# A change to a kernel

A Trainium2 kernel in raw Bass. Each change is traced through the code before it is run; then its result is given, and at the end why.

## The inputs

From the reference program:

~~~python
D_MODEL = 1024
BATCH = 1
SEQ = 2048
DEPTH = 1
HEAD_DIM = 64
N_HEADS_A = 8
N_HEADS_B = 8
WIDTH_A = N_HEADS_A * HEAD_DIM
WIDTH_B = N_HEADS_B * HEAD_DIM
MIX_WIDTH = WIDTH_A + WIDTH_B
IN_SIZES = (WIDTH_A, WIDTH_A, WIDTH_A, WIDTH_B, WIDTH_B, WIDTH_B, MIX_WIDTH)
IN_COLS = sum(IN_SIZES)
DILATED_CONFIGS = ((128, 1), (512, 4), (2048, 16))
BLK = 128
N_BUCKETS = 32
MAX_DISTANCE = 2048
LN_EPS = 1e-5
DEEPNORM_ALPHA = (2.0 * DEPTH) ** 0.25
DEEPNORM_BETA = (8.0 * DEPTH) ** -0.25
kernel_name = "hybrid_dilated_stickbreaking_deepnorm"
_drawn_inputs = setup_inputs
def setup_inputs(seed: int = 0) -> dict:
    key = jax.random.key(seed)
    ks = jax.random.split(key, 10)
    x = jax.random.normal(ks[0], (BATCH, SEQ, D_MODEL), jnp.float32)
    ln0_g = 1.0 + 0.02 * jax.random.normal(ks[1], (D_MODEL,), jnp.float32)
    ln0_b = 0.02 * jax.random.normal(ks[2], (D_MODEL,), jnp.float32)
    col_scale = np.ones((IN_COLS,), np.float32)
    offs = np.concatenate([[0], np.cumsum(IN_SIZES)])
    col_scale[offs[2]:offs[3]] = DEEPNORM_BETA
    col_scale[offs[5]:offs[6]] = DEEPNORM_BETA
    w_in = (jax.random.normal(ks[3], (DEPTH, D_MODEL, IN_COLS), jnp.float32)
            * (D_MODEL ** -0.5) * jnp.asarray(col_scale))
    w_out = (jax.random.normal(ks[4], (DEPTH, MIX_WIDTH, D_MODEL), jnp.float32)
             * (MIX_WIDTH ** -0.5) * DEEPNORM_BETA)
    b_out = 0.02 * jax.random.normal(ks[5], (DEPTH, D_MODEL), jnp.float32)
    ln_g = 1.0 + 0.02 * jax.random.normal(ks[6], (DEPTH, D_MODEL), jnp.float32)
    ln_b = 0.02 * jax.random.normal(ks[7], (DEPTH, D_MODEL), jnp.float32)
    rel_bias = 0.5 * jax.random.normal(ks[8], (N_BUCKETS, N_HEADS_A), jnp.float32)
    return {"x": x, "ln0_g": ln0_g, "ln0_b": ln0_b, "w_in": w_in, "w_out": w_out,
            "b_out": b_out, "ln_g": ln_g, "ln_b": ln_b, "rel_bias": rel_bias}
def setup_inputs(seed=0):
    import zlib
    import numpy as np
    out = dict(_drawn_inputs(seed))
    spreads = {}
    factors = {'ln0_b': 2.73, 'b_out': 3.228, 'ln_g': 2.74, 'ln_b': 2.868, 'rel_bias': 8.0}
    for name, (base, spread) in spreads.items():
        noise = np.random.default_rng([zlib.crc32(name.encode()), seed]).standard_normal(out[name].shape)
        drawn = base * np.exp(spread * noise) if base else spread * noise
        out[name] = __import__('jax').numpy.asarray(drawn.astype(out[name].dtype))
    for name, factor in factors.items():
        out[name] = (out[name] * factor).astype(out[name].dtype)
    return out
~~~

## The kernel

This version passes the check below. Parts that the changes do not touch are left out, as marked.

~~~python
from contextlib import ExitStack
import numpy as np
import concourse.bass as bass
from concourse import mybir
F32 = mybir.dt.float32
F32R = mybir.dt.float32r
ALU = mybir.AluOpType
ACT = mybir.ActivationFunctionType
T = 2048
D = 1024
DH = 64
HEADS = 8
WIDTH = HEADS * DH
IN_COLS = 6 * WIDTH + 2 * WIDTH
GATE_COL = 6 * WIDTH
P = 128
KD = D // P
TB = T // P
CH = 512
NCH = T // CH
QB = CH // P
DILATIONS = (1, 4, 16)
BAND = 128
N_BUCKETS = 32
MAX_DISTANCE = 2048
TOE = 3 * P
MASKED = -1e30
EPS = 1e-5
ALPHA = 2.0 ** 0.25
SCALE = DH ** -0.5
ROW = DH + 2
def at(it, per_turn, n):
    return it * per_turn + n
def behind(it, before, s, steps, lag):
    if s >= lag:
        return (it, s - lag) if s - lag < steps else None
    return None if before is None else (before, s - lag + steps)
# ... lines 38 to 57 left out
def block_selector():
    sel = np.zeros((QB, CH), np.float32)
    for b in range(QB):
        sel[b, b * P:(b + 1) * P] = 1.0
    return sel
def stick_mask():
    m = np.zeros((P, CH), np.float32)
    for q in range(P):
        m[q, CH - P + q:] = 1.0
    return m
class Memory:
    def __init__(self, nc, stack):
        self.nc, self.stack = nc, stack
        self.semaphores = []
    def sb(self, name, shape, dtype=F32):
        return self.stack.enter_context(self.nc.sbuf_tensor(name, shape, dtype))
    def ps(self, name, shape=(P, CH)):
        return self.stack.enter_context(self.nc.psum_tensor(name, list(shape), F32))
    def ring(self, name, n, shape, dtype=F32):
        return [self.sb(f"{name}{i}", shape, dtype) for i in range(n)]
    def banks(self, name, n):
        return [self.ps(f"{name}{i}") for i in range(n)]
    def sems(self, name, n):
        return [self.sem(f"{name}{i}") for i in range(n)]
    def sem(self, name):
        self.semaphores.append(self.stack.enter_context(self.nc.semaphore(name)))
        return self.semaphores[-1]
SEGMENTS = (("qk", 3 * WIDTH, 2 * WIDTH, 8), ("vb", 5 * WIDTH, 0, 4), ("va", 2 * WIDTH, 0, 4),
            ("gate", GATE_COL + WIDTH, WIDTH, 4), ("qk", 0, 0, 8), ("gate", GATE_COL, 0, 4))
TILES = [(kind, row + P * j, j) for kind, _, row, tiles in SEGMENTS for j in range(tiles)]
W_TILES = 20
A_TILES = len(TILES) - W_TILES
def front_phase(nc, block, x, w_tiles, ln_g, ln_b, rel_bias, onehot, toe_d, qk_hi_d, qk_lo_d, gate_d, va_d, dv_d,
                vend_d, wa_d, h_d, toe_moves, ident, mv, rstd, h_hi, h_lo):
    toe_sent, toe_spread, toe_stored = toe_moves
    LEAD = 3
    STEPS = NCH * KD
    TAKEN_AT = (1, 3, 5)
    X_SLOTS, W_SLOTS, ST_SLOTS, ACC_SLOTS, T_SLOTS, V_SLOTS = 8, 3, 2, 4, 2, 2
    GROUPS = [(t, ch) for ch in range(NCH) for t in range(LEAD)]
    GROUPS += [(t, ch) for t in range(LEAD, W_TILES) for ch in range(NCH)]
    MAIN = LEAD * NCH
    A_AT, A_SLOTS = (36, 38, 40, 42, 44, 46, 66, 68, 70, 72, 74, 76), 4
    H_FIRST = 26
    LEFT = 2
    KIND = [TILES[t][0] for t, _ in GROUPS]
    V_INDEX = {}
    for n, kind in enumerate(KIND):
        if kind in ("vb", "va"):
            V_INDEX[n] = len(V_INDEX)
    V_GROUPS = list(V_INDEX)
    STORES = {"qk": 2, "gate": 1, "vb": 1, "va": 6}
    VB_FIRST = next(n for n, kind in enumerate(KIND) if kind == "vb")
    VB_LAST = max(n for n, kind in enumerate(KIND) if kind == "vb")
    def stored_by(n):
        return 16 * sum(STORES[KIND[i]] for i in range(n % ST_SLOTS, n + 1, ST_SLOTS))
    def of_kind(n, kinds):
        return sum(k in kinds for k in KIND[:n + 1])
    with ExitStack() as stack:
        m = Memory(nc, stack)
        x_sb = m.ring("x_sb", X_SLOTS, [P, D])
        stats = m.ring("stats", 2, [P, 12])
        neg_half = m.sb("neg_half", [P, 1])
        shift = m.sb("shift", [P, QB])
        g_col = m.sb("g_col", [P, KD])
        b_col = m.sb("b_col", [P, KD])
        rb = m.sb("rb", [N_BUCKETS + 1, HEADS])
        w_raw = m.sb("w_raw", [P, KD, P])
        w_hi = m.ring("w_hi", W_SLOTS, [P, KD, P], F32R)
        w_lo = m.ring("w_lo", W_SLOTS, [P, KD, P], F32R)
        st = m.ring("st", ST_SLOTS, [P, 2 * CH])
        vt = m.ring("vt", 2, [P, CH + 2])
        tin = m.ring("tin", 2, [P, CH])
        vend = m.sb("vend", [P, 4, 2, TB])
        vend_t = m.sb("vend_t", [2 * TB, CH])
        tp = m.banks("ln_tp", T_SLOTS)
        acc = m.banks("proj", ACC_SLOTS)
        vtp = m.banks("vtp", V_SLOTS)
        toe_ps = (vtp[0], vtp[1], tp[0])
        first_acc = acc + vtp
        x_loaded = m.sems("x_loaded", X_SLOTS)
        col_loaded, toe_loaded = m.sem("col_loaded"), m.sem("toe_loaded")
        ident_step, rb_set = m.sem("ident_step"), m.sem("rb_set")
        stats_done, mv_done, var_done, rstd_done = (m.sem("stats_done"), m.sem("mv_done"), m.sem("var_done"),
                                                    m.sem("rstd_done"))
        xh_done, tp_done = m.sem("xh_done"), m.sem("tp_done")
        shift_step, shift_done, x_first_done = m.sem("shift_step"), m.sem("shift_done"), m.sem("x_first_done")
        full_done, hi_done, lo_done = m.sem("h_full_done"), m.sem("h_hi_done"), m.sem("h_lo_done")
        toe_mm, toe_out = m.sem("toe_mm"), m.sem("toe_out")
        toe_row_d = nc.dram_tensor("toe_row_d", [3, HEADS, TOE], F32)
        w_first_loaded = m.sems("w_first_loaded", LEAD)
        wa_loaded, wa_stored = m.sems("wa_raw_loaded", A_SLOTS), m.sems("wa_stored", A_SLOTS)
        wa_hi_done, wa_split, h_stored = m.sem("wa_hi_done"), m.sem("wa_split"), m.sem("h_stored")
        w_loaded, w_hi_done, w_split = m.sem("w_loaded"), m.sem("w_hi_done"), m.sem("w_split")
        proj_done = m.sem("proj_done")
        first_done, second_done = m.sem("first_done"), m.sem("second_done")
        vt_done, tin_done, vtp_done = m.sem("vt_done"), m.sem("tin_done"), m.sem("vtp_done")
        vend_hi, vend_done, vend_tp, vend_copied = (m.sem("vend_hi"), m.sem("vend_done"), m.sem("vend_tp"),
                                                    m.sem("vend_copied"))
        vend_stored = m.sem("vend_stored")
        st_stored = m.sems("st_stored", ST_SLOTS)
        def w_slot(t):
            return t % W_SLOTS
        def acc_of(n):
            return first_acc[n % len(first_acc)] if n < MAIN else acc[n % ACC_SLOTS]
        def held_by(n):
            if n < MAIN:
                return n - len(first_acc) if n >= len(first_acc) else None
            if n < MAIN + ACC_SLOTS:
                return max(i for i in range(MAIN) if i % len(first_acc) == n % ACC_SLOTS)
            return n - ACC_SLOTS
        def wa_slot(a, part):
            return x_sb[2 * (a % A_SLOTS) + part][:].rearrange("p (k c) -> p k c", k=KD)
        def raw_of(t):
            if 0 < t < LEAD:
                return x_sb[X_SLOTS - LEAD + t][:].rearrange("p (k c) -> p k c", k=KD)
            return w_raw[:]
        def store(sp, n):
            t, ch = GROUPS[n]
            kind, row, j = TILES[t]
            cols = slice(ch * CH, (ch + 1) * CH)
            sp.wait_ge(second_done, n + 1)
            done = st_stored[n % ST_SLOTS]
            hi, lo = st[n % ST_SLOTS][:, 0:CH], st[n % ST_SLOTS][:, CH:2 * CH]
            if kind == "qk":
                sp.dma_start(qk_hi_d[row:row + P, cols], hi).then_inc(done, 16)
                sp.dma_start(qk_lo_d[row:row + P, cols], lo).then_inc(done, 16)
            elif kind == "gate":
                sp.dma_start(gate_d[row:row + P, cols], lo).then_inc(done, 16)
            elif kind == "vb":
# ... lines 188 to 196 left out
        def close(sp):
            for n in range(len(GROUPS) - LEFT, len(GROUPS)):
                store(sp, n)
# ... lines 200 to 208 left out
            def load_x(n):
                if n >= X_SLOTS:
                    sp.wait_ge(tp_done, KD * ((n - X_SLOTS) // QB + 1))
                sp.dma_start(x_sb[n % X_SLOTS][:], x[n * P:(n + 1) * P, :]) \
                    .then_inc(x_loaded[n % X_SLOTS], 16)
            def load_w(t):
                if t >= LEAD:
                    sp.wait_ge(w_split, t)
                done = w_first_loaded[t] if t < LEAD else w_loaded
                sp.dma_start(raw_of(t), w_tiles[t]).then_inc(done, 16)
            def load_wa(a):
                if a == 0:
                    sp.wait_ge(toe_stored, 16 * 12)
                if a >= A_SLOTS:
                    sp.wait_ge(wa_stored[a % A_SLOTS], 32 * (a // A_SLOTS))
                sp.dma_start(wa_slot(a, 0), w_tiles[W_TILES + a]).then_inc(wa_loaded[a % A_SLOTS], 16)
            def store_wa(a):
                sp.wait_ge(wa_split, a + 1)
                for part in range(2):
                    sp.dma_start(wa_d[a, part], wa_slot(a, 1 - part)).then_inc(wa_stored[a % A_SLOTS], 16)
            def store_h(i):
                sp.wait_ge(lo_done, STEPS)
                for part, h in enumerate((h_hi, h_lo)):
                    sp.dma_start(h_d[i, part], h[2 + i][:].bitcast(F32)).then_inc(h_stored, 16)
# ... lines 233 to 278 left out
        def _(pool):
# ... lines 280 to 305 left out
            PAIRED = [(c, h) for c in range(3) for h in range(0, HEADS, 2)]
# ... lines 307 to 438 left out
            def norm_first(n):
                act.wait_ge(shift_done, n + 1)
                act.activation(x_sb[n][:], x_sb[n][:], ACT.Identity, scale=rstd[:, n:n + 1], bias=shift[:, n:n + 1]) \
                    .then_inc(x_first_done, 1)
# ... lines 443 to 490 left out
            def normalise(n):
                dve.wait_ge(rstd_done, n + 1)
                dve.tensor_scalar(x_sb[n % X_SLOTS][:], x_sb[n % X_SLOTS][:], mv[:, n, 0:1],
                                  rstd[:, n:n + 1], ALU.subtract, ALU.mult).then_inc(xh_done, 1)
            def low_w(t):
                dve.wait_ge(w_hi_done, t + 1)
                dve.tensor_tensor(w_lo[w_slot(t)][:], raw_of(t), w_hi[w_slot(t)][:].bitcast(F32),
                                  ALU.subtract).then_inc(w_split, 1)
            def low_h(s):
                g, k = divmod(s, KD)
                dve.wait_ge(hi_done, s + 1)
                dve.tensor_tensor(h_lo[g][:, k, :], tp[s % T_SLOTS][:], h_hi[g][:, k, :].bitcast(F32),
                                  ALU.subtract).then_inc(lo_done, 1)
# ... lines 504 to 587 left out
    def __init__(self, close, stored, banks, results, values):
        self.close, self.stored = close, stored
        self.banks, self.results = banks, results
        self.values = values
class HeadTiles:
    QK_LOADS = 5
    FIRST_LOADS = 2 * QK_LOADS
    def __init__(self, nc, stack, h_hi, h_lo, h_last):
        m = Memory(nc, stack)
        hi, lo = h_hi[:].rearrange("p k c -> p (k c)"), h_lo[:].rearrange("p k c -> p (k c)")
        last = h_last[:].rearrange("p k c -> p (k c)")
# ... lines 599 to 604 left out
        self.first_loaded, self.zeros_set = m.sem("a_first_loaded"), m.sem("a_q_zeros_set")
    def add_odd(self, nc, stack):
        m = Memory(nc, stack)
        for tiles, name in ((self.k_both, "k_both"), (self.q_hi2, "q_hi2"), (self.q_lo0, "q_lo0")):
            tiles.append(m.sb(name, [P, T], F32R)[:])
    def add_ordered(self, nc, stack):
        m = Memory(nc, stack)
        self.k_res = {1: m.sb("k_res4", [P, T], F32R)}
        self.q_hi_res[1] = m.sb("q_hi_res4", [P, T], F32R)
        self.q_lo_res[1] = m.sb("q_lo_res4", [P, T], F32R)
    def set_zeros(self, pool, q_lo):
        pool.memset(q_lo[DH:P, :].bitcast(F32), 0.0).then_inc(self.zeros_set, 1)
# ... lines 617 to 626 left out
        for tile, half, src, row in ((self.k_both, 0, qk_hi_d, k), (self.k_both, DH, qk_lo_d, k),
                                     (self.q_hi2, 0, qk_hi_d, q), (self.q_hi2, DH, qk_hi_d, q),
                                     (self.q_lo0, 0, qk_lo_d, q)):
            sp.dma_start(tile[par][half:half + DH, cols].bitcast(F32), src[bass.ds(row, DH), cols]) \
                .then_inc(loaded, 16)
    def load_bias(self, sp, toe_d, head, par):
        for c in range(3):
            flat = toe_d[c, bass.ds(head, 1), :, :].rearrange("o a b -> o (a b)")
            band = flat[:, P - 1:P - 1 + P * (TOE - 1)].rearrange("o (i u) -> (o i) u", u=TOE - 1)
            sp.dma_start(self.bias[par][:, c, :], band[:, 0:2 * P]).then_inc(self.bias_loaded[par], 16)
def stick_phase(nc, block, front, heads, a_stored, y_stored, h_hi, h_lo, wa_d, h_d, qk_hi_d, qk_lo_d, gate_d, dv_d, vend_d,
                toe_d, selector, mask, ident, y_d):
    QB_STEPS = NCH * (NCH + 1) // 2 * QB
    UNITS = [(h, g, c) for h in range(HEADS) for g in range(NCH) for c in range(g, -1, -1)]
    STEPS = len(UNITS) * QB
    GROUPS = HEADS * NCH
    LAST = [QB * n + QB - 1 for n, (h, g, c) in enumerate(UNITS) if c == 0]
    TRANSPOSE_LAG, HIGH_LAG, LOW_LAG, VALUES_LAG = 8, 8, 8, 11
    W_SLOTS, W_IN, Z_SLOTS, T_SLOTS, PART_SLOTS, Q_SLOTS = 12, 4, 2, 2, 4, 3
    Q_ROW, K_ROW = 2 * WIDTH, 3 * WIDTH
    A_GROUPS = A_TILES * NCH
    A_STEPS = A_GROUPS * KD * 3
    FIRST = KD * 3
    H_PIECES = 4
    def keys(n):
        (h, g, c), i = UNITS[n // QB], n % QB
        return P * (i + 1) if c == g else CH
    def first_block(n):
        (h, g, c), j = UNITS[n // QB], n % QB
        return j if c == g else 0
    def deal():
        vector = [0.11 + 0.00225 * keys(n) + (0.06 + 0.001 * (CH - P * first_block(n))) for n in range(STEPS)]
        tensor = [0.00091 * keys(n) + 0.00132 * (CH - P * first_block(n)) for n in range(STEPS)]
        low, high = 0.5, 4.0
        for _ in range(50):
            mid = (low + high) / 2
            if sum(max(mid * v - t, 0.0) for v, t in zip(vector, tensor)) < (A_STEPS - FIRST) * 0.227:
                low = mid
            else:
                high = mid
        done, out = 0.227 * FIRST, []
        for v, t in zip(vector, tensor):
            done += max(high * v - t, 0.0)
            out.append(min(A_STEPS, int(done / 0.227 + 0.5)))
        out[-1] = A_STEPS
        return out
    DEALT = deal()
    A_END = [next(s for s in range(STEPS) if DEALT[s] >= (a + 1) * KD * 3) for a in range(A_GROUPS)]
    FIRST_FREE = next(n for n in range(GROUPS) if LAST[n] > A_END[A_TILES * (NCH - 1) - 1])
    def a_group(a):
        kind, row, _ = TILES[W_TILES + a % A_TILES]
        return kind, row, a // A_TILES
    A_STORES = [2 if a_group(a)[0] == "qk" else 1 for a in range(A_GROUPS)]
    def a_stored_by(a):
        return 16 * sum(A_STORES[a % 2:a + 1:2])
    with ExitStack() as stack:
        m = Memory(nc, stack)
        w = m.ring("w", W_IN, [P, CH])
        W = m.ring("W", W_SLOTS, [P, CH])
        gate = m.ring("gate", 2, [DH, CH])
        v_end = m.ring("v_end", 2, [QB, NCH, 2 * DH], F32R)
        sel = m.sb("sel", [QB, CH], F32R)
        m.sb("gap_values", [P, 464])
        dv = m.ring("dv", 2, [P, TB, 2 * DH], F32R)
        zeros = m.sb("zeros", [P, CH])
        m.sb("gap_weights", [P, 560])
        wa_hi, wa_lo, q_hi2, q_lo0, k_both = [], [], [], [], []
        for slot in range(2):
            wa_hi.append(m.sb(f"wa_hi{slot}", [P, KD, P], F32R))
            wa_lo.append(m.sb(f"wa_lo{slot}", [P, KD, P], F32R))
        k_both.append(m.sb("kb_both0", [P, T], F32R))
        for slot in range(Q_SLOTS):
            q_hi2.append(m.sb(f"qb_hi2{slot}", [P, CH], F32R))
            q_lo0.append(m.sb(f"qb_lo0{slot}", [P, CH], F32R))
        k_both.append(m.sb("kb_both1", [P, T], F32R))
        st = m.ring("st_a", 2, [P, 2 * CH])
        WT_hi = m.ring("WT_hi", PART_SLOTS, [P, CH], F32R)
        WT_lo = m.ring("WT_lo", PART_SLOTS, [P, CH], F32R)
        o_low = m.ring("o_low", 2, [DH, CH])
        y_sum = m.ring("y_sum", 2, [DH, CH])
        ones_above = m.sb("ones_above", [P, CH])
        z_ps, t_ps, o_ps = m.banks("z_ps", Z_SLOTS), m.banks("wt_ps", T_SLOTS), m.banks("o_ps", 2)
        acc = m.banks("proj_a", 2)
        k_loaded = [m.sems(f"kb{par}_loaded", NCH) for par in range(2)]
        dv_loaded = [m.sems(f"dv{par}_loaded", NCH) for par in range(2)]
        q_loaded, gate_loaded = m.sems("qb_loaded", Q_SLOTS), m.sems("b_gate_loaded", 2)
        v_end_loaded = m.sems("v_end_loaded", 2)
        sel_loaded, mask_loaded, sel_done = m.sem("sel_loaded"), m.sem("mask_loaded"), m.sem("sel_done")
        zeros_set, q_zeros_set = m.sem("b_zeros_set"), m.sem("b_q_zeros_set")
        wa_loaded, h_loaded = m.sems("wa_loaded", 2), m.sems("h_loaded", 2)
        a_done, a_first, a_second = m.sem("a_done"), m.sem("a_first"), m.sem("a_second")
        z_done, w_done, scan_done = m.sem("z_done"), m.sem("w_done"), m.sem("scan_done")
        t_done, hi_done, lo_done = m.sem("wt_done"), m.sem("wt_hi_done"), m.sem("wt_lo_done")
        av_done, low_copied, sum_done, y_done = (m.sem("b_av_done"), m.sem("o_low_copied"),
                                                 m.sem("y_sum_done"), m.sem("b_y_done"))
        def store_y(sp, n):
            h, g = divmod(n, NCH)
            sp.wait_ge(y_done, n + 1)
            sp.dma_start(y_d[WIDTH + h * DH:WIDTH + (h + 1) * DH, g * CH:(g + 1) * CH], y_sum[n % 2][:]) \
                .then_inc(y_stored[n % 2], 16)
        def store_a(sp, a):
            kind, row, ch = a_group(a)
            cols = slice(ch * CH, (ch + 1) * CH)
            sp.wait_ge(a_second, a + 1)
            hi, lo = st[a % 2][:, 0:CH], st[a % 2][:, CH:2 * CH]
            if kind == "qk":
                sp.dma_start(qk_hi_d[row:row + P, cols], hi).then_inc(a_stored[a % 2], 16)
                sp.dma_start(qk_lo_d[row:row + P, cols], lo).then_inc(a_stored[a % 2], 16)
            else:
                sp.dma_start(gate_d[row:row + P, cols], lo).then_inc(a_stored[a % 2], 16)
        def close(sp):
            store_a(sp, A_GROUPS - 1)
            store_y(sp, GROUPS - 1)
        @block.sync
        def _(sp):
            def load_k(h, c):
                if h >= 2:
                    sp.wait_ge(z_done, QB_STEPS * (h - 1))
                cols = slice(c * CH, (c + 1) * CH)
                row = K_ROW + h * DH
                sp.dma_start(k_both[h % 2][0:DH, cols].bitcast(F32), qk_hi_d[row:row + DH, cols]) \
                    .then_inc(k_loaded[h % 2][c], 16)
                sp.dma_start(k_both[h % 2][DH:P, cols].bitcast(F32), qk_lo_d[row:row + DH, cols]) \
                    .then_inc(k_loaded[h % 2][c], 16)
            def load_q(n):
                if n >= Q_SLOTS:
                    sp.wait_ge(z_done, LAST[n - Q_SLOTS] + 1)
                h, g = divmod(n, NCH)
# ... lines 755 to 758 left out
            def load_dv(h, c):
                if h >= 2:
                    sp.wait_ge(av_done, QB_STEPS * (h - 1))
                sp.dma_start(dv[h % 2][:, c * QB:(c + 1) * QB, :].bitcast(F32),
                             dv_d[c * CH:(c + 1) * CH, h, :].rearrange("(b p) x -> p b x", p=P)) \
                    .then_inc(dv_loaded[h % 2][c], 16)
            def load_v_end(h):
                if h >= 2:
                    sp.wait_ge(av_done, QB_STEPS * (h - 1))
                sp.dma_start(v_end[h % 2][:].bitcast(F32),
                             vend_d[:, h, :, :].rearrange("(g b) a d -> b g (a d)", b=QB)) \
                    .then_inc(v_end_loaded[h % 2], 16)
            def load_gate(n):
                if n >= 2:
                    sp.wait_ge(y_done, n - 1)
                h, g = divmod(n, NCH)
                sp.dma_start(gate[n % 2][:], gate_d[WIDTH + h * DH:WIDTH + (h + 1) * DH, g * CH:(g + 1) * CH]) \
                    .then_inc(gate_loaded[n % 2], 16)
            def load_wa(a):
                if a >= 2:
                    sp.wait_ge(a_done, a - 1)
                for part, tile in enumerate((wa_hi, wa_lo)):
                    sp.dma_start(tile[a % 2][:].bitcast(F32), wa_d[a % A_TILES, part]).then_inc(wa_loaded[a % 2], 16)
            def load_h(ch, piece):
                sp.wait_ge(a_done, A_TILES * (ch - 1))
                part, piece = divmod(piece, H_PIECES)
                ks = slice(piece * KD // H_PIECES, (piece + 1) * KD // H_PIECES)
                tile = (h_hi, h_lo)[part][ch % 2]
                sp.dma_start(tile[:, ks, :].bitcast(F32), h_d[ch - 2, part, :, ks, :]).then_inc(h_loaded[ch % 2], 16)
            def load_first(upto):
                cols = slice(0, T - CH) if upto < NCH else slice(T - CH, T)
                stored = A_TILES * (upto - 1) + 4
                sp.wait_ge(a_done, A_TILES * (NCH - 1))
                sp.wait_ge(a_stored[stored % 2], a_stored_by(stored))
                heads.load_qk(sp, qk_hi_d, qk_lo_d, 0, 0, heads.first_loaded, cols)
            def load_first_bias():
                heads.load_bias(sp, toe_d, 0, 0)
            later = {}
            def plan(s, what, *args):
                later.setdefault(s, []).append((what, args))
# ... lines 799 to 963 left out
            def copy_low(group):
                act.wait_ge(av_done, LAST[group] + 1)
                if group >= 2:
                    act.wait_ge(sum_done, group - 1)
                act.activation(o_low[group % 2][:], o_ps[group % 2][DH:P, :], ACT.Copy).then_inc(low_copied, 1)
# ... lines 969 to 1012 left out
            def add_halves(group):
                dve.wait_ge(low_copied, group + 1)
                if group >= 2:
                    dve.wait_ge(y_stored[group % 2], 16 * (group // 2))
                dve.tensor_tensor(y_sum[group % 2][:], o_ps[group % 2][0:DH, :], o_low[group % 2][:],
                                  ALU.add).then_inc(sum_done, 1)
            def second(a):
                dve.wait_ge(a_first, a + 1)
                hi, lo = st[a % 2][:, 0:CH], st[a % 2][:, CH:2 * CH]
                if a_group(a)[0] == "qk":
                    dve.tensor_tensor(lo.bitcast(F32R), acc[a % 2][:], hi, ALU.subtract).then_inc(a_second, 1)
                else:
                    dve.tensor_tensor(lo, acc[a % 2][:], hi, ALU.mult).then_inc(a_second, 1)
            dve.memset(zeros[:], 0.0).then_inc(zeros_set, 1)
            dve.wait_ge(zeros_set, 1)
            dve.wait_ge(mask_loaded, 16)
            for s in range(STEPS + VALUES_LAG + 2):
                if s < STEPS:
                    scan(s)
                if s == LOW_LAG - 1:
                    dve.wait_ge(sel_loaded, 16)
                    dve.tensor_copy(sel[:], y_sum[0][0:QB, :]).then_inc(sel_done, 1)
                if 0 <= s - LOW_LAG < STEPS:
                    low_part(s - LOW_LAG)
                for a in range(A_GROUPS):
                    if A_END[a] == s - 1:
                        second(a)
                if s - VALUES_LAG - 1 in LAST:
                    add_halves(LAST.index(s - VALUES_LAG - 1))
    stored = [(a_stored[slot], a_stored_by(A_GROUPS - 2 + slot)) for slot in range(2)]
    stored += [(y_stored[slot], 16 * GROUPS // 2) for slot in range(2)]
    return StickEnd(close, stored, [(w_done, STEPS), (lo_done, STEPS), (a_second, A_GROUPS)], (sum_done, GROUPS),
                    (av_done, QB_STEPS * (HEADS - 1)))
def dilated_phase(nc, block, stick, heads, tail, w_out, qk_hi_d, qk_lo_d, gate_d, va_d, toe_d, ident, y_d):
    TURN_HEADS = 2
    PAIRS = HEADS // TURN_HEADS
    NTILE = TB
    ORDER = (2, 1, 0)
    def tiles_of(c):
        per = TB // DILATIONS[c]
        return [(r * per + n, r, n) for r in range(DILATIONS[c]) for n in range(per)]
    def make_bunches():
        out = []
        for c in ORDER:
            tiles, size = tiles_of(c), (4 if c == 2 else 2)
            for a in range(0, NTILE, size):
                col, bunch = 0, []
                for idx, r, n in tiles[a:a + size]:
                    nk = 1 if n == 0 else 2
                    bunch.append((c, idx, r, n, nk, col))
                    col += nk * P
                out.append((bunch, col))
        return out
    BUNCHES = make_bunches()
    NB = len(BUNCHES)
    STEPS = TURN_HEADS * NB
    OBANKS = 3 * NTILE // 4
    def bank_of(c, idx):
        return ORDER.index(c) * (NTILE // 4) + idx // 4
    LAG_T, LAG_H, LAG_L, LAG_V, LAG_O = 2, 2, 2, 4, 5
    WEIGH_AT, PAIR_AT = 4, 13
    assert WEIGH_AT + 1 >= LAG_O
    NEG_SLOTS, SCORE_SLOTS, PART_SLOTS = 2, 4, 4
    BANKS_AFTER = [[bank for bank in range(OBANKS)
                    if bank in [bank_of(t[0], t[1]) for t in bunch if t[1] % 4 == 3]] for bunch, _ in BUNCHES]
    with ExitStack() as stack:
        m = Memory(nc, stack)
        o_low = m.ring("oa_low", 2, [P, 4, DH])
        neg_s = m.ring("neg_s", NEG_SLOTS, [P, CH])
        va2 = m.sb("va2", [P, TB, 2 * DH], F32R)
        heads.add_odd(nc, stack)
        k_both, q_hi2, q_lo0, bias = heads.k_both, heads.q_hi2, heads.q_lo0, heads.bias
        PT_hi = m.ring("PT_hi", PART_SLOTS, [P, CH], F32R)
        PT_lo = m.ring("PT_lo", PART_SLOTS, [P, CH], F32R)
        prob = m.ring("prob", SCORE_SLOTS, [P, CH])
        heads.add_ordered(nc, stack)
        v = [m.sb("va0", [P, TB, 2 * DH], F32R), m.sb("va1", [P, TB, 2 * DH], F32R), va2]
        rows, moved, gate, y_pos, term = tail.rows, tail.moved, tail.gate, tail.y_pos, tail.term
        neg_m, diff, weight, den, factor = tail.neg_m, tail.diff, tail.weight, tail.den, tail.factor
        s_ps, t_ps = m.banks("s_ps", 2), m.banks("pt_ps", 2)
        o_ps, y_ps = m.banks("oa_ps", 2), m.banks("y_ps", 2)
        move_d = [nc.dram_tensor(f"move{i}_d", [T, ROW], F32) for i in range(2)]
        qk_loaded, bias_loaded = heads.qk_loaded, heads.bias_loaded
        v_loaded = m.sems("va_loaded", 3)
        ordered, pool_passed = m.sem("a_ordered"), m.sem("a_pool_passed")
        gate_loaded, rows_back = tail.gate_loaded, tail.rows_back
        s_done, min_done, exp_done = m.sem("s_done"), m.sem("min_done"), m.sem("exp_done")
        pt_done, hi_done, lo_done = m.sem("pt_done"), m.sem("pt_hi_done"), m.sem("pt_lo_done")
        pv_done, low_copied, rows_done = m.sem("pv_done"), m.sem("oa_low_copied"), m.sem("rows_done")
        second_moved = m.sem("second_moved")
        sp_passed = m.sem("a_sp_passed")
        passed = m.sem("a_passed")
        small, diff_done, weigh_done = m.sem("small_step"), m.sem("diff_done"), m.sem("weigh_done")
        exp_small = m.sem("exp_small")
        pool_step, merged = m.sem("pool_step"), m.sem("merged")
        y_done, gated = m.sem("y_transposed"), m.sem("gated")
        y_stored = m.sem("a_y_stored")
        V_LOADS = (1, 1, 1)
        SMALL = 6
        MOVES = 16 * (1 + P // 32 * DILATIONS[1])
        tail.all_rows_back, tail.all_gates_loaded = MOVES * HEADS, 16 * PAIRS
        def run_turns(eng, one_step):
            for s in range(STEPS):
                one_step(0, None, s)
            with eng.Fori(1, PAIRS) as it:
                for s in range(STEPS):
                    one_step(it, it - 1, s)
            for s in range(STEPS, STEPS + LAG_O):
                one_step(PAIRS - 1, None, s)
        @block.sync
        def _(sp):
            def load_values(head, c):
                src = va_d[c][bass.ds(head, 1), :, :, :] if c < 2 else va_d[c][bass.ds(head, 1), :, :]
                src = src.rearrange(("o p n x -> (o p) (n x)", "o (p r) n x -> (o p) (r n x)", "o (p r) x -> (o p) (r x)")[c],
                                    p=P)
                sp.dma_start(v[c][:].bitcast(F32), src.rearrange("p (n x) -> p n x", x=2 * DH)).then_inc(v_loaded[c], 16)
            def finish(pair):
                for ch in range(NCH):
                    sp.wait_ge(gated, 2 + at(pair, NCH, ch + 1))
                    sp.dma_start(y_d[bass.ds(pair * P, P), ch * CH:(ch + 1) * CH],
                                 gate[:, ch * CH:(ch + 1) * CH]).then_inc(y_stored, 16)
                sp.wait_ge(y_stored, at(pair, 16 * NCH, 16 * NCH))
            def load_gate(pair):
                sp.dma_start(gate[:], gate_d[bass.ds(pair * P, P), :]).then_inc(gate_loaded, 16)
            def load_head(it, par):
                if par == 1:
                    if not (isinstance(it, int) and it == 0):
                        sp.wait_ge(min_done, 2 + at(it, STEPS, 0))
                else:
                    sp.wait_ge(min_done, 2 + at(it, STEPS, -NB))
                heads.load_qk(sp, qk_hi_d, qk_lo_d, at(it, 2, par), par, qk_loaded[par])
                heads.load_bias(sp, toe_d, at(it, 2, par), par)
            def rows_of(it, par, c):
                sp.wait_ge(rows_done, 2 + at(it, 2 * OBANKS, par * OBANKS + bank_of(c, NTILE - 1) + 1))
# ... lines 1147 to 1155 left out
            def move_first(it, par):
                for g in range(P // 32):
                    for r in range(DILATIONS[1]):
                        sp.dma_start(moved[r:P:4, 0, g::4, :], rows[par][32 * g:32 * g + 32, 1, 4 * r:4 * r + 4, :]) \
                            .then_inc(rows_back, 16)
# ... lines 1161 to 1295 left out
            def high_part(it, b):
                width = BUNCHES[b % NB][1]
                act.wait_ge(pt_done, SCORE_SLOTS + at(it, STEPS, b + 1))
                act.wait_ge(pv_done, at(it, STEPS, b + 1))
                act.activation(PT_hi[b % PART_SLOTS][:, 0:width], t_ps[b % 2][:, 0:width], ACT.Copy).then_inc(hi_done, 1)
            def copy_low(it, par, bank, b):
                n = par * OBANKS + bank
                act.wait_ge(pv_done, PART_SLOTS + at(it, STEPS, b + 1))
                act.wait_ge(rows_done, at(it, 2 * OBANKS, n + 1))
                src = o_ps[n % 2][:].rearrange("p (i a d) -> p i a d", i=4, a=2)
                act.activation(o_low[n % 2][:], src[:, :, 1, :], ACT.Copy).then_inc(low_copied, 1)
            def exp_weights(it, par):
                act.wait_ge(diff_done, at(it, 2, par + 1))
                act.activation(weight[:], diff[:], ACT.Exp).then_inc(exp_small, 1)
# ... lines 1310 to 1354 left out
            def stat(par, c, k):
                t = rows[par][:, 0, :, :] if c == 0 else moved[:, c - 1, :, :]
                return t[:, :, DH + k]
            def step(ins, it, par, k):
                ins.then_inc(small, 1)
                dve.wait_ge(small, at(it, 2 * SMALL, par * SMALL + k))
# ... lines 1361 to 1451 left out
class Tail:
    K_ORDER = (4, 5, 6, 7, 0, 1, 2, 3)
    FIRST, AHEAD, RAW = 3, 2, 3
    K_AHEAD = 4
    def __init__(self, nc, stack, heads, h_hi, h_lo):
        m = Memory(nc, stack)
        self.rows = m.ring("rows", 2, [P, 3, TB, ROW])
        self.moved = m.sb("moved", [P, 2, TB, ROW])
        self.y_pos = m.sb("y_pos", [P, TB, P])
        self.term = m.sb("term", [P, TB, DH])
        self.gate = m.sb("gate_a", [P, T])
        self.neg_m = m.sb("neg_m", [P, TB])
        self.diff, self.weight, self.den, self.factor = (m.sb(name, [P, 3, TB])
                                                         for name in ("diff", "weight", "den", "factor"))
        hi, lo = h_hi[:].rearrange("p k c -> p (k c)"), h_lo[:].rearrange("p k c -> p (k c)")
        self.wo_hi = [hi[:, i * D:(i + 1) * D] for i in range(self.AHEAD)]
        self.wo_lo = [hi[:, (self.AHEAD + i) * D:(self.AHEAD + i + 1) * D] for i in range(self.AHEAD)]
        tokens = self.FIRST * P
        self.y_raw, self.y_hi, self.y_lo = (
            tile[:, 0:self.K_AHEAD * tokens].rearrange("p (k t) -> p k t", t=tokens)
            for tile in (heads.q_hi_res[2], lo, heads.q_lo_res[2]))
        mid = (KD - 1 - self.K_AHEAD) * tokens
        self.mid_hi, self.mid_lo = (
            lo[:, self.K_AHEAD * tokens + i * mid:self.K_AHEAD * tokens + (i + 1) * mid]
            .rearrange("p (k t) -> p k t", t=tokens) for i in range(2))
        self.wo_raw = [self.rows[0][:].rearrange("p c n x -> p (c n x)")[:, i * D:(i + 1) * D] for i in range(self.RAW)]
        self.rows_back, self.gate_loaded = m.sem("rows_back"), m.sem("gate_a_loaded")
        self.raw_loaded, self.y_loaded = m.sems("wo_raw_loaded", self.RAW), m.sem("y_ahead_loaded")
        self.ahead_hi, self.ahead_done = m.sem("ahead_hi"), m.sem("ahead_done")
    def load_wo(self, sp, i, w_out):
        k = self.K_ORDER[i]
        sp.dma_start(self.wo_raw[i % self.RAW], w_out[k * P:(k + 1) * P, :]).then_inc(self.raw_loaded[i % self.RAW], 16)
    def load_ahead(self, sp, w_out, y_d):
        k = self.K_ORDER[0]
        sp.dma_start(self.y_raw.bitcast(F32), y_d[k * P:(k + self.K_AHEAD) * P, 0:self.FIRST * P]
                     .rearrange("(k p) t -> p k t", p=P)).then_inc(self.y_loaded, 16)
        for i in range(self.RAW):
            self.load_wo(sp, i, w_out)
    def split_ahead(self, pool):
        pool.wait_ge(self.y_loaded, 16)
        pool.tensor_copy(self.y_hi, self.y_raw.bitcast(F32)).then_inc(self.ahead_hi, 1)
        pool.wait_ge(self.ahead_hi, 1)
        pool.tensor_tensor(self.y_lo, self.y_raw.bitcast(F32), self.y_hi.bitcast(F32), ALU.subtract) \
            .then_inc(self.ahead_done, 1)
        for i in range(self.AHEAD):
            pool.wait_ge(self.raw_loaded[i], 16)
            pool.tensor_copy(self.wo_hi[i], self.wo_raw[i]).then_inc(self.ahead_hi, 1)
            pool.wait_ge(self.ahead_hi, i + 2)
            pool.tensor_tensor(self.wo_lo[i], self.wo_raw[i], self.wo_hi[i].bitcast(F32), ALU.subtract) \
                .then_inc(self.ahead_done, 1)
def output_phase(nc, block, banks, tail, x, mv_all, rstd_all, y_d, w_out, ident, ln0_g, ln0_b, b_out, ln_g, ln_b, out):
    FIRST, AHEAD, RAW, K_ORDER, K_AHEAD = tail.FIRST, tail.AHEAD, tail.RAW, tail.K_ORDER, tail.K_AHEAD
    HALVES = D // CH
    LAST_K = K_ORDER[-1]
    LOADED = [k for k in range(KD) if k != LAST_K]
    MIDDLE = K_ORDER[K_AHEAD:-1]
    ORDINARY = KD - AHEAD
    TRANSPOSED = {4: (0, 1), 5: (2, 3)}
    Y_SLOTS = 2
    SPLIT_BEHIND = {n: n + FIRST + 1 for n in range(1, 5)}
    SPLIT_BEHIND.update({n: n + FIRST for n in range(6, TB - FIRST)})
    with ExitStack() as stack:
        m = Memory(nc, stack)
        wo_hi = m.sb("wo_hi", [P, ORDINARY, D], F32R)
        wo_lo = m.sb("wo_lo", [P, ORDINARY, D], F32R)
        y3_hi, y3_lo = m.sb("y3_hi", [P, T], F32R), m.sb("y3_lo", [P, T], F32R)
        mid_raw = m.sb("y_mid", [P, len(MIDDLE), FIRST * P])
        mid_hi, mid_lo = tail.mid_hi, tail.mid_lo
        y_sb = m.ring("y_sb", Y_SLOTS, [P, len(LOADED), P])
        y_hi = m.ring("y_hi", Y_SLOTS, [P, len(LOADED), P], F32R)
        y_lo = m.ring("y_lo", Y_SLOTS, [P, len(LOADED), P], F32R)
        g_res, b_res = m.sb("g_res", [P, D]), m.sb("b_res", [P, D])
        stats = m.ring("stats4_", 2, [P, 12])
        mv = m.ring("mv4_", 2, [P, 2])
        rstd = m.ring("rstd4_", 2, [P, 1])
        neg_half = m.sb("neg_half4", [P, 1])
        rows, moved, gate = tail.rows[1], tail.moved, tail.gate
        neg_m, diff, weight, den, factor = tail.neg_m, tail.diff, tail.weight, tail.den, tail.factor
        free = [tile[:].rearrange("p a b c -> p (a b c)") for tile in (tail.rows[0], tail.rows[1])]
        g_row, b_row = (free[0][:, i * D:(i + 1) * D] for i in range(2))
        base = [free[1][:, i * D:(i + 1) * D] for i in range(FIRST)]
        res = [moved[:].rearrange("p a b c -> p (a b c)")[:, i * D:(i + 1) * D] for i in range(2)]
        u = [tail.y_pos[:].rearrange("p a b -> p (a b)")[:, i * D:(i + 1) * D] for i in range(2)]
        b_out_row = tail.term[:].rearrange("p a b -> p (a b)")
        acc = m.banks("out_ps", FIRST * HALVES)
        y_ps = m.banks("y3_ps", 2)
        mid_loaded, y_loaded = m.sem("y_mid_loaded"), m.sems("y4_loaded", Y_SLOTS)
        x_loaded = m.sems("x4_loaded", FIRST)
        res_rows_loaded, out_rows_loaded = m.sem("res_rows_loaded"), m.sem("out_rows_loaded")
        rows_scaled, rows_ready, neg_half_set = m.sem("rows_scaled"), m.sem("rows_ready"), m.sem("neg_half4_set")
        least_step, diff_done, exp_done = m.sem("least4_step"), m.sem("diff4_done"), m.sem("exp4_done")
        sums_step, weigh_done, merge_step, merged = (m.sem("sums4_step"), m.sem("weigh4_done"), m.sem("merge4_step"),
                                                     m.sem("merged4"))
        y3_transposed, gated, y3_hi_done, y3_split = (m.sem("y3_transposed"), m.sem("gated4"), m.sem("y3_hi_done"),
                                                      m.sem("y3_split"))
        mid_hi_done, mid_split = m.sem("y_mid_hi_done"), m.sem("y_mid_split")
        wo_hi_done, wo_split = m.sem("wo_hi_done"), m.sem("wo_split")
        y_hi_done, y_split = m.sem("y_hi_done"), m.sem("y_split")
        base_step, base_done = m.sem("base_step"), m.sem("base_done")
        mm_done, sum_done, stats_done, mv_done = (m.sem("out_mm_done"), m.sem("u_done"),
                                                  m.sem("stats4_done"), m.sem("mv4_done"))
        var_done, rstd_done, norm_step, res_done = (m.sem("var4_done"), m.sem("rstd4_done"),
                                                    m.sem("norm_step"), m.sem("res_done"))
        stored = m.sems("out_stored", 2)
        def wo(part, i):
            if i < AHEAD:
                return (tail.wo_hi, tail.wo_lo)[part][i]
            return (wo_hi, wo_lo)[part][:, i - AHEAD, :]
        def y_of(part, n, k):
            if k == LAST_K:
                return (y3_hi, y3_lo)[part][:, n * P:(n + 1) * P]
            if n >= FIRST:
                return (y_hi, y_lo)[part][n % Y_SLOTS][:, LOADED.index(k), :]
            tile, first = ((mid_hi, mid_lo)[part], MIDDLE[0]) if k in MIDDLE else ((tail.y_hi, tail.y_lo)[part], K_ORDER[0])
            return tile[:, k - first, n * P:(n + 1) * P]
        @block.sync
        def _(sp):
            def load_y(n):
                if n >= FIRST + Y_SLOTS:
                    sp.wait_ge(y_split, n - FIRST - Y_SLOTS + 1)
                slot, cols = n % Y_SLOTS, slice(n * P, (n + 1) * P)
                for first, end in ((0, LAST_K), (LAST_K + 1, KD)):
                    at_k = LOADED.index(first)
                    sp.dma_start(y_sb[slot][:, at_k:at_k + end - first, :],
                                 y_d[first * P:end * P, cols].rearrange("(k p) t -> p k t", p=P)).then_inc(y_loaded[slot], 16)
            def load_x(n):
                if n >= FIRST:
                    sp.wait_ge(sum_done, HALVES * (n - FIRST + 1))
                sp.dma_start(base[n % FIRST], x[n * P:(n + 1) * P, :]).then_inc(x_loaded[n % FIRST], 16)
            def store(n):
                sp.wait_ge(res_done, n + 1)
                sp.dma_start(out[n * P:(n + 1) * P, :], res[n % 2]).then_inc(stored[n % 2], 16)
# ... lines 1584 to 1683 left out
            def high_wo(i):
                act.wait_ge(tail.raw_loaded[i % RAW], 16 * (i // RAW + 1))
                act.activation(wo(0, i), tail.wo_raw[i % RAW], ACT.Copy).then_inc(wo_hi_done, 1)
            def high_last(ch):
                act.wait_ge(gated, ch + 1)
                cols = slice(ch * CH, (ch + 1) * CH)
                act.activation(y3_hi[:, cols], gate[:, cols], ACT.Copy).then_inc(y3_hi_done, 1)
# ... lines 1691 to 1716 left out
            def stat(c, k):
                t = rows[:, 0, :, :] if c == 0 else moved[:, c - 1, :, :]
                return t[:, :, DH + k]
# ... lines 1720 to 1742 left out
            def split_wo(i):
                dve.wait_ge(wo_hi_done, i - AHEAD + 1)
                dve.tensor_tensor(wo(1, i), tail.wo_raw[i % RAW], wo(0, i).bitcast(F32), ALU.subtract).then_inc(wo_split, 1)
# ... lines 1746 to 1751 left out
            def split_last(ch):
                cols = slice(ch * CH, (ch + 1) * CH)
                dve.wait_ge(y3_hi_done, ch + 1)
                dve.tensor_tensor(y3_lo[:, cols], gate[:, cols], y3_hi[:, cols].bitcast(F32), ALU.subtract) \
                    .then_inc(y3_split, 1)
            def split_y(n):
                slot = n % Y_SLOTS
                dve.wait_ge(y_hi_done, n - FIRST + 1)
                dve.tensor_tensor(y_lo[slot][:], y_sb[slot][:], y_hi[slot][:].bitcast(F32), ALU.subtract).then_inc(y_split, 1)
# ... lines 1761 to 1768 left out
                def add(half):
                    cols = slice(half * CH, (half + 1) * CH)
                    dve.wait_ge(mm_done, HALVES * n + half + 1)
                    dve.tensor_tensor(u[n % 2][:, cols], acc[(n % FIRST) * HALVES + half][:],
                                      base[n % FIRST][:, cols], ALU.add).then_inc(sum_done, 1)
                def half_stats(half):
                    dve.wait_ge(sum_done, HALVES * n + half + 1)
                    return dve.bn_stats(stats[n % 2][:, 6 * half:6 * half + 6], u[n % 2][:, half * CH:(half + 1) * CH])
# ... lines 1777 to 1790 left out
                if n == 0:
                    dve.wait_ge(out_rows_loaded, 16 * 2)
                if n >= 2:
                    dve.wait_ge(stored[n % 2], 16 * (n // 2))
                pieces = (slice(0, D),) if n + 1 < TB else (slice(0, CH), slice(CH, D))
                for i, cols in enumerate(pieces):
                    dve.scalar_tensor_tensor(r[:, cols], u[n % 2][:, cols], mv[n % 2][:, 0:1], g_row[:, cols],
                                             ALU.subtract, ALU.mult).then_inc(norm_step, 1)
                    dve.wait_ge(norm_step, n + i + 1)
                    dve.scalar_tensor_tensor(r[:, cols], r[:, cols], rstd[n % 2][:], b_row[:, cols], ALU.mult, ALU.add) \
                        .then_inc(res_done, 1)
            weigh_maxima()
            split_wo(2)
            weigh_sums()
            split_wo(3)
            dve.wait_ge(mid_hi_done, 1)
            dve.tensor_tensor(mid_lo, mid_raw[:], mid_hi.bitcast(F32), ALU.subtract).then_inc(mid_split, 1)
            split_wo(4)
            split_wo(5)
            split_wo(6)
            gate_last(0)
            gate_last(1)
            split_wo(7)
            split_last(0)
            dve.wait_ge(rows_scaled, 2)
            dve.tensor_tensor(b_res[:], b_res[:], b_out_row, ALU.add).then_inc(rows_ready, 1)
            dve.wait_ge(rows_ready, 1)
            make_base(0)
            gate_last(2)
            gate_last(3)
            add_base(0)
            split_y(FIRST)
            split_last(1)
            make_base(1)
            split_y(FIRST + 1)
            normalise(0)
            for n in range(1, TB):
                add_base(n)
                if n + 1 < TB:
                    make_base(n + 1)
                if n == 1:
                    split_last(2)
                    split_last(3)
                if n in SPLIT_BEHIND:
                    split_y(SPLIT_BEHIND[n])
                normalise(n)
def build(nc, x, ln0_g, ln0_b, w_tiles, w_out, b_out, ln_g, ln_b, rel_bias, onehot, selector, mask, out):
    toe_d = nc.dram_tensor("toe_d", [3, HEADS, P, TOE], F32)
    qk_hi_d = nc.dram_tensor("qk_hi_d", [4 * WIDTH, T], F32)
    qk_lo_d = nc.dram_tensor("qk_lo_d", [4 * WIDTH, T], F32)
    gate_d = nc.dram_tensor("gate_d", [2 * WIDTH, T], F32)
    va_d = [nc.dram_tensor("va1_d", [HEADS, P, TB, 2 * DH], F32), nc.dram_tensor("va4_d", [HEADS, CH, NCH, 2 * DH], F32),
            nc.dram_tensor("va16_d", [HEADS, T, 2 * DH], F32)]
    dv_d = nc.dram_tensor("dv_d", [T, HEADS, 2 * DH], F32)
    vend_d = nc.dram_tensor("vend_d", [TB, HEADS, 2, DH], F32)
    y_d = nc.dram_tensor("y_d", [2 * WIDTH, T], F32)
    wa_d = nc.dram_tensor("wa_d", [A_TILES, 2, P, KD, P], F32)
    h_d = nc.dram_tensor("h_d", [2, 2, P, KD, CH], F32)
    with ExitStack() as stack:
        ident = stack.enter_context(nc.sbuf_tensor("ident", [P, P], F32))
        mv = stack.enter_context(nc.sbuf_tensor("mv", [P, TB, 2], F32))
        rstd = stack.enter_context(nc.sbuf_tensor("rstd", [P, TB], F32))
        toe_moves = Memory(nc, stack).sems("toe_moves", 3)
        with ExitStack() as held:
            h_hi = [held.enter_context(nc.sbuf_tensor("h_hi0", [P, KD, CH], F32R))]
            h_lo = [held.enter_context(nc.sbuf_tensor("h_lo0", [P, KD, CH], F32R))]
            with nc.Block() as block:
                h_hi.append(held.enter_context(nc.sbuf_tensor("h_hi1", [P, KD, CH], F32R)))
                with ExitStack() as mixing:
                    h_lo.append(mixing.enter_context(nc.sbuf_tensor("h_lo1", [P, KD, CH], F32R)))
                    with ExitStack() as front:
                        front_hi = h_hi + [front.enter_context(nc.sbuf_tensor(f"h_hi{ch}", [P, KD, CH], F32R)) for ch in (2, 3)]
                        front_lo = h_lo + [front.enter_context(nc.sbuf_tensor(f"h_lo{ch}", [P, KD, CH], F32R)) for ch in (2, 3)]
                        front_end = front_phase(nc, block, x, w_tiles, ln0_g, ln0_b, rel_bias, onehot, toe_d, qk_hi_d, qk_lo_d,
                                                gate_d, va_d, dv_d, vend_d, wa_d, h_d, toe_moves, ident, mv, rstd, front_hi,
                                                front_lo)
                    heads = HeadTiles(nc, held, h_hi[0], h_lo[0], h_hi[1])
                    between = Memory(nc, held)
                    a_stored, b_stored = between.sems("a_stored", 2), between.sems("b_y_stored", 2)
                    stick_end = stick_phase(nc, block, front_end, heads, a_stored, b_stored, h_hi, h_lo, wa_d, h_d, qk_hi_d,
                                            qk_lo_d, gate_d, dv_d, vend_d, toe_d, selector, mask, ident, y_d)
                tail = Tail(nc, held, heads, h_hi[0], h_lo[0])
                banks = dilated_phase(nc, block, stick_end, heads, tail, w_out, qk_hi_d, qk_lo_d, gate_d, va_d, toe_d, ident,
                                      y_d)
                output_phase(nc, block, banks, tail, x, mv, rstd, y_d, w_out, ident, ln0_g, ln0_b, b_out, ln_g, ln_b, out)
def lay_out(x, w_in):
    w = np.asarray(w_in)[0]
    cols = [w[:, c:c + tiles * P] for _, c, _, tiles in SEGMENTS]
    w = np.concatenate(cols, axis=1).reshape(KD, P, len(TILES), P)
    return np.ascontiguousarray(np.asarray(x)[0]), np.ascontiguousarray(w.transpose(2, 1, 0, 3))
def kernel(x, ln0_g, ln0_b, w_in, w_out, b_out, ln_g, ln_b, rel_bias):
    from concourse import bacc
    from concourse.bass_utils import run_bass_kernel_spmd
    x2, w_tiles = lay_out(x, w_in)
    arrays = {
        "in_x": x2, "in_ln0_g": np.asarray(ln0_g), "in_ln0_b": np.asarray(ln0_b),
        "in_w_tiles": w_tiles, "in_w_out": np.ascontiguousarray(np.asarray(w_out)[0]),
        "in_b_out": np.ascontiguousarray(np.asarray(b_out)[0]),
        "in_ln_g": np.ascontiguousarray(np.asarray(ln_g)[0]),
        "in_ln_b": np.ascontiguousarray(np.asarray(ln_b)[0]),
        "in_rel_bias": np.asarray(rel_bias),
        "in_onehot": bucket_onehot(), "in_selector": block_selector(), "in_mask": stick_mask(),
    }
    nc = bacc.Bacc("TRN2", target_bir_lowering=False, num_devices=1)
    args = [nc.dram_tensor(name, a.shape, mybir.dt.from_np(a.dtype), kind="ExternalInput").ap()
            for name, a in arrays.items()]
    out = nc.dram_tensor("out_dram", (T, D), F32, kind="ExternalOutput").ap()
    build(nc, *args, out)
    result = run_bass_kernel_spmd(nc, [arrays], core_ids=[0])
    return np.asarray(result.results[0]["out_dram"]).reshape(1, T, D)
~~~

## The check

Each version is built for the chip and then run in the instruction-level simulator with its race detector on. The run must end, and the outputs must be finite and agree with the reference within bounds. A version can fail by a data race, a semaphore race, a deadlock, NaN or inf, wrong values, a read of memory that it has not written, or a refusal by the build. The simulator fills memory that was never written with NaN and refuses most reads of bytes that still belong to an earlier tile. The race detector takes semaphore waits and drains, with what follows from them, as order. Queue order serves between TensorE's matmuls and transposes, except in the row-tile case below; on another engine it does not order a compute instruction's write after an earlier compute instruction's read, whatever the distance. It also counts as data races, when nothing orders them, two engines on one PSUM bank and 32-partition quadrant, reads included; two matmuls from different row tiles of one tiling mode into one bank and quadrant; and two Pool instructions in which different Q7 cores both read or both write the same 16 partitions, the cores being counted from each operand's start partition. A wait on an engine's compute instruction covers its earlier compute instructions. Most reads of SBUF or PSUM bytes last written under another tensor's name are refused, padding included.

## Change 1, to the kernel above

~~~diff
--- before.py
+++ after.py
@@ -122,6 +122,7 @@
         g_col = m.sb("g_col", [P, KD])
         b_col = m.sb("b_col", [P, KD])
         rb = m.sb("rb", [N_BUCKETS + 1, HEADS])
+        m.sb("gap_before_w", [P, 24])
         w_raw = m.sb("w_raw", [P, KD, P])
         w_hi = m.ring("w_hi", W_SLOTS, [P, KD, P], F32R)
         w_lo = m.ring("w_lo", W_SLOTS, [P, KD, P], F32R)
@@ -686,10 +687,10 @@
         gate = m.ring("gate", 2, [DH, CH])
         v_end = m.ring("v_end", 2, [QB, NCH, 2 * DH], F32R)
         sel = m.sb("sel", [QB, CH], F32R)
-        m.sb("gap_values", [P, 464])
+        m.sb("gap_values", [P, 480])
         dv = m.ring("dv", 2, [P, TB, 2 * DH], F32R)
         zeros = m.sb("zeros", [P, CH])
-        m.sb("gap_weights", [P, 560])
+        m.sb("gap_weights", [P, 544])
         wa_hi, wa_lo, q_hi2, q_lo0, k_both = [], [], [], [], []
         for slot in range(2):
             wa_hi.append(m.sb(f"wa_hi{slot}", [P, KD, P], F32R))
@@ -1078,6 +1079,7 @@
     with ExitStack() as stack:
         m = Memory(nc, stack)
         o_low = m.ring("oa_low", 2, [P, 4, DH])
+        m.sb("gap_values_a", [P, 16])
         neg_s = m.ring("neg_s", NEG_SLOTS, [P, CH])
         va2 = m.sb("va2", [P, TB, 2 * DH], F32R)
         heads.add_odd(nc, stack)
@@ -1512,6 +1514,7 @@
     SPLIT_BEHIND.update({n: n + FIRST for n in range(6, TB - FIRST)})
     with ExitStack() as stack:
         m = Memory(nc, stack)
+        m.sb("gap_before_wo", [P, 16])
         wo_hi = m.sb("wo_hi", [P, ORDINARY, D], F32R)
         wo_lo = m.sb("wo_lo", [P, ORDINARY, D], F32R)
         y3_hi, y3_lo = m.sb("y3_hi", [P, T], F32R), m.sb("y3_lo", [P, T], F32R)
@@ -1850,6 +1853,7 @@
         ident = stack.enter_context(nc.sbuf_tensor("ident", [P, P], F32))
         mv = stack.enter_context(nc.sbuf_tensor("mv", [P, TB, 2], F32))
         rstd = stack.enter_context(nc.sbuf_tensor("rstd", [P, TB], F32))
+        stack.enter_context(nc.sbuf_tensor("gap_before_h", [P, 16], F32))
         toe_moves = Memory(nc, stack).sems("toe_moves", 3)
         with ExitStack() as held:
             h_hi = [held.enter_context(nc.sbuf_tensor("h_hi0", [P, KD, CH], F32R))]
~~~

### Trace

1. The hunks, in order:
   - front_phase: a new unused tensor `gap_before_w`, 24 floats = 96 bytes, in front of `w_raw`. It moves `w_raw`, `w_hi`, `w_lo`, `st`, `vt`, `tin`, `vend` and `vend_t`.
   - stick_phase: `gap_values` goes from 464 to 480 floats and `gap_weights` from 560 to 544. `dv` and `zeros` move by 64 bytes; the rest does not.
   - dilated_phase: `gap_values_a`, 64 bytes, after `o_low`, moves `neg_s`, `va2` and everything behind.
   - output_phase: `gap_before_wo`, 64 bytes, in front of `wo_hi`, moves the whole phase.
   - build: `gap_before_h`, 64 bytes, after `rstd`, moves everything behind it.
   - No semaphore, PSUM bank, loop or index changes.

2. Does it fit? Small tensors are counted at 32-byte granularity. Base: 512 + 128 + 64 = 704, now 768. Eight h tiles: 131072. `x_sb`: 32768, reaching 163840. `stats`: 96, and five small ones: 160, reaching 164096. Gap: 96, reaching 164192. `w_raw`, `w_hi`, `w_lo`: 7 * 4096, reaching 192864. `st`: 8192, reaching 201056. `vt`: 2 * 2080, reaching 205216. `tin`: 4096. `vend`: 512. `vend_t`: 2048, reaching 211872. With the base this is 212640. The Trainium skill's SBUF page puts the usable size at about 208 KiB = 212992, so by that figure 352 bytes remain. At 64-byte granularity the sum is 212928, right at the limit.

3. The other phases, relative to the h base: stick ends at 210944 (211712 absolute). Dilated ends at 208768. Output reaches 204160 after `b_res`, plus a few hundred bytes. All fit.

4. The phases share one `nc.Block()`, so reused bytes depend on waits chosen per old tensor. Does a moved boundary bring in an old owner that the waits do not cover? Front to stick first. `w` starts at 65536, `W` ends at 98304, `gate` at 102400, `v_end` at 106496, `sel` at 108544. `dv` now covers 110464 to 126848 (was 110400 to 126784), inside the old `h_lo2`/`h_lo3`, whose border 114688 lies within `dv0` either way. `zeros` ends at 128896. 128896 + 544 * 4 = 131072, so `wa_hi[0]` still starts exactly at `x_sb[0]`.

5. Stick above 163840 against the moved front tiles: `qb_hi22` at 163840 to 165888 covers the small tiles and part of `w_raw`. `qb_lo02` ends at 167936, inside `w_raw` (164192 to 168288, was 164096 to 168192). `kb_both1` to 176128 meets `w_raw`, `w_hi0` and `w_hi1` (ends 176480, was 176384). `st_a0` to 180224 meets `w_hi1`, `w_hi2`; `st_a1` to 184320 meets `w_hi2`, `w_lo0`. `WT_hi0` meets `w_lo0` (ends 184672) and `w_lo1`; `WT_hi2` at 188416 meets `w_lo1`, `w_lo2`. `WT_lo0` at 192512 meets `w_lo2` (ends 192864) and `st0`; `WT_lo2` at 196608 meets `st0`, `st1`. The old overhang was 256 bytes, now 352: the same owners.

6. End of that region: `o_low0` 200704 to 202752 meets `st1` (ends 201056) and `vt0`. `o_low1` meets `vt0` (ends 203136) and `vt1`. `y_sum0` at 204800 meets `vt1` (ends 205216) and `tin0`. `y_sum1` at 206848 meets `tin0` (ends 207264) and `tin1`. `ones_above` at 208896 meets `tin1` (ends 209312), `vend`, `vend_t`. No new pair.

7. Stick to dilated: Tail starts at 49152 and ends at 104256, `o_low` at 106304, the gap at 106368. `neg_s0` to 108416 meets `v_end1` (ends 106496) and `sel`, as before. `neg_s1` ends at 110464, so `va2` is exactly `dv0`, odd `k_both` exactly `dv1`, and odd `q_hi2` starts on `zeros`. Had only stick moved, `va2` would have started in the gap and odd `k_both` would have covered the tail of `dv0`; the 16 floats prevent it.

8. Later dilated tiles: odd `q_hi2` ends at 135040 in `wa_hi0` (to 135168). `q_lo0` ends at 143232 in `wa_hi1` (to 143360). `PT_hi1` ends at 147328 in `wa_lo1` (to 147456). `PT_lo2` starts at 155520 in `kb_both0` (to 155648). `prob3` ends at 167808 in `qb_lo02` (to 167936). `k_res4` ends at 176000 before 176128. `q_hi_res4` ends at 184192 before 184320, `va0` at 200576 before 200704, `va1` at 208768 before 208896. Each border used to sit 192 bytes short of the stick border and is now 128 short: never crossed.

9. Dilated to output: `wo_hi` slot 0 is 104320 to 108416, covering `o_low` and `neg_s0` and ending on `neg_s0`'s end as before. Everything behind moves by the same 64 in both phases, so the pairs are identical. Tail's own tiles keep their place against the h tiles.

10. Is any gap read, or a name doubled? No printed line reads one, and the names differ. 64 and 96 keep fp32 alignment. The hidden part of HeadTiles.`__init__` is not shown; its printed inputs are views of h tiles, which move as a whole.

11. Nothing closes as a fault. The riskiest access is `va2`'s load over `dv0`, closed by `gap_values_a` matching the larger `gap_values`. The remaining risk is the 352-byte margin. The forecast is a pass.

Verdict before the run: it passes the check (chance of passing: 91 in 100).

### Result

The version passed the check. It also gave the right result on a Trainium2 chip.

## Why change 1 passed

A near version failed with a data race:

~~~text
RaceCondition: Single-core race (core 0)
READ(dv1) without proper synchronization with prior op WRITE(va2) that updates va_loaded2 to 16, but this READ only waited on va_loaded2 >= 0. The prior op is SDMA packets on HWDGE queue of SP (qSPDynamicHW) engines 0,1,2,3,4,5,6,7,8,9,10,11,12,13,14,15 (#743 on engine 0).
Prior Instruction I-14240 :  SP DMACopy wait:S[b_av_done]>=280 out=[dt.float32@va2_set:[[2048, 128], [1, 2048]]] in=[dt.float32@va16_d_set:[[2048, 128], [1, 2048]]] queue=qSPDynamicHW mode=Copy oob_is_err=True cce_op=AluOpType.bypass single_packet=False ant_dge_precooked=True  update:S[va_loaded2]+=16
[cut]
~~~

From that version to this one:

~~~diff
--- before.py
+++ after.py
@@ -688,8 +688,8 @@
         v_end = m.ring("v_end", 2, [QB, NCH, 2 * DH], F32R)
         sel = m.sb("sel", [QB, CH], F32R)
-        m.sb("gap_values", [P, 448])
+        m.sb("gap_values", [P, 480])
         dv = m.ring("dv", 2, [P, TB, 2 * DH], F32R)
         zeros = m.sb("zeros", [P, CH])
-        m.sb("gap_weights", [P, 576])
+        m.sb("gap_weights", [P, 544])
         wa_hi, wa_lo, q_hi2, q_lo0, k_both = [], [], [], [], []
         for slot in range(2):
~~~

The closest place is the values load of the dilated phase. `va2` is filled while the stick phase may still work on its last head. The message shows that load waiting for `b_av_done>=280`, and the code gives `QB_STEPS * (HEADS - 1)` = 40 * 7 = 280. That frees `dv0`, last used by head 6, but not `dv1`, which head 7 reads.

So `va2` must stay below `dv1`. Measured from the first h tile, the new `gap_values_a` puts `va2` at 110464 to 118656. With `gap_values` at 480 floats, `dv0` is exactly 110464 to 118656 and `dv1` starts where `va2` ends.

The near version had 448 floats there. Its `dv1` began at 118528, so the last 128 bytes per partition of `va2` fell on it. Its run reports this pair: `READ(dv1)` against `WRITE(va2)`, the load waiting only for 280.

`gap_weights` falls from 576 to 544 floats, which keeps `wa_hi` at 131072.

The deciding rule is the code's own: a wait frees only the old tensors whose last uses it covers, so the new tensor must not reach one that no wait of its writer covers. The message confirms it, and the addresses come from the printed shapes.

The trace in hindsight. The forecast was right. Step 7 decided it: `va2` is exactly `dv0`, though it never quotes the 280 wait that makes `dv1` the danger.

Step 2 is false: "Small tensors are counted at 32-byte granularity" with "`stats`: 96". Two 48-byte tensors rounded that way take 128. Its sum becomes 212672, and with a usable size of about 212,800 "352 bytes remain" becomes about 150. Step 5 inherits this: "256 bytes, now 352" is 288 and 384, with the same owners. The ends given in steps 5 and 6 for the front tiles are likewise 32 bytes too low, and the "352-byte margin" of step 11 is about 150. The real rounding is not printed. The pass settles that the build has room.

Steps 5 to 9 take the owners' waits partly from left-out lines, and step 10 assumes HeadTiles only takes views. The pass supports both for this layout.

To carry over. When padding moves tensors reused across phases without a barrier, recompute both phases' borders and check that each early load stays inside the old tensor its wait frees, here `va2` within `dv0` at `b_av_done>=280`.
